# A change to a kernel

A Trainium2 kernel in Tile for eight cores. Each change is traced through the code before it is run; then its result is given, and at the end why.

## The inputs

From the reference program:

~~~python
D_MODEL = 1024
BATCH = 1
SEQ = 512
DEPTH = 2
N_MIXERS = 2
N_HEADS = 16
A_LATENT = 128
A_VHEAD = 64
IDX_HEADS = 8
IDX_DIM = 64
TOPK_MAX = 256
Q_BLOCK = 128
B_KV_HEADS = 2
B_HEAD_DIM = 64
WINDOW = 128
D_FF = ((8 * D_MODEL + 3 * 256 - 1) // (3 * 256)) * 256
REL_BUCKETS = 32
REL_MAX_DIST = 128
EPS = 1e-6
A_SIZES = [N_HEADS * A_LATENT, A_LATENT, IDX_HEADS * IDX_DIM, IDX_DIM, IDX_HEADS]
A_IN = sum(A_SIZES)
B_SIZES = [N_HEADS * B_HEAD_DIM, B_KV_HEADS * B_HEAD_DIM, B_KV_HEADS * B_HEAD_DIM]
B_IN = sum(B_SIZES)
N_A_LAYERS = (DEPTH + 1) // 2
N_B_LAYERS = DEPTH // 2
kernel_name = "hybrid_dsa_swa_sink_t5bias_swiglu"
_drawn_inputs = setup_float32
def setup_float32(seed: int = 0) -> dict:
    key = jax.random.key(0)
    ks = jax.random.split(key, 20)
    f = jnp.float32
    def w(k, shape, fan_in):
        return jax.random.normal(k, shape, f) * (fan_in ** -0.5)
    def gain(k, shape):
        return 1.0 + 0.02 * jax.random.normal(k, shape, f)
    return {
        "x": jax.random.normal(ks[0], (BATCH, SEQ, D_MODEL), f),
        "rel_bias": 0.5 * jax.random.normal(ks[1], (REL_BUCKETS, N_HEADS), f),
        "attn_norm": gain(ks[2], (DEPTH, D_MODEL)),
        "ffn_norm": gain(ks[3], (DEPTH, D_MODEL)),
        "final_norm": gain(ks[4], (D_MODEL,)),
        "a_w_in": w(ks[5], (N_A_LAYERS, D_MODEL, A_IN), D_MODEL),
        "a_latent_norm": gain(ks[6], (N_A_LAYERS, A_LATENT)),
        "a_w_uv": w(ks[7], (N_A_LAYERS, N_HEADS, A_LATENT, A_VHEAD), A_LATENT),
        "a_w_out": w(ks[8], (N_A_LAYERS, N_HEADS * A_VHEAD, D_MODEL), N_HEADS * A_VHEAD),
        "b_w_in": w(ks[9], (N_B_LAYERS, D_MODEL, B_IN), D_MODEL),
        "b_b_in": 0.02 * jax.random.normal(ks[10], (N_B_LAYERS, B_IN), f),
        "b_sinks": 0.5 * jax.random.normal(ks[11], (N_B_LAYERS, N_HEADS), f),
        "b_w_out": w(ks[12], (N_B_LAYERS, N_HEADS * B_HEAD_DIM, D_MODEL), N_HEADS * B_HEAD_DIM),
        "b_b_out": 0.02 * jax.random.normal(ks[13], (N_B_LAYERS, D_MODEL), f),
        "ffn_w_gate_up": w(ks[14], (DEPTH, D_MODEL, 2 * D_FF), D_MODEL),
        "ffn_w_down": w(ks[15], (DEPTH, D_FF, D_MODEL), D_FF),
    }
def setup_float32(seed=0):
    import zlib
    import numpy as np
    out = dict(_drawn_inputs(seed))
    spreads = {}
    factors = {'ffn_norm': 2.842,
     'final_norm': 8.289,
     'a_latent_norm': 6.796,
     'b_b_in': 21.914,
     'b_sinks': 31.51,
     'b_b_out': 18.451}
    for name, (base, spread) in spreads.items():
        noise = np.random.default_rng([zlib.crc32(name.encode()), seed]).standard_normal(out[name].shape)
        drawn = base * np.exp(spread * noise) if base else spread * noise
        out[name] = __import__('jax').numpy.asarray(drawn.astype(out[name].dtype))
    for name, factor in factors.items():
        out[name] = (out[name] * factor).astype(out[name].dtype)
    return out
def setup_inputs():
    return {k: jnp.asarray(v).astype(jnp.bfloat16) for k, v in setup_float32(0).items()}
~~~

## The kernel

This version passes the check below. Parts that the changes do not touch are left out, as marked.

~~~python
import ml_dtypes
import numpy as np
import concourse.bass as bass
from concourse import mybir
G8 = [list(range(8))]
BF = mybir.dt.bfloat16
F32 = mybir.dt.float32
AF = mybir.ActivationFunctionType
ALU = mybir.AluOpType
AX = mybir.AxisListType
NEG = -1e30
DFF_C = 352
EPS = 1e-6
ALL = ("core_a", "core_b", "hbm")
def input_shard_spec():
    return {
        "rel_bias": (None, ALL),
        "a_w_uv": (None, ALL, None, None),
        "a_w_out": (None, ALL, None),
        "b_sinks": (None, ALL),
        "b_w_out": (None, ALL, None),
        "ffn_w_down": (None, ALL, None),
    }
def _bucket(n):
    n = np.maximum(n, 0)
    nf = np.maximum(n, 16).astype(np.float32)
    large = 16 + (np.log(nf / np.float32(16)) / np.float32(np.log(8.0)) * np.float32(16)).astype(np.int32)
    large = np.minimum(large, 31)
    return np.where(n < 16, n, large)
# ... lines 30 to 48 left out
    oh = np.zeros((33, 768), np.float32)
# ... lines 50 to 52 left out
    oh[b, x] = 1.0
# ... lines 54 to 59 left out
class Plan:
    LAT = 0.16
    def __init__(self, slots):
        self.eng = {}
        self.done = {}
        self.slots = {k: [0.0] * n for k, n in slots.items()}
        self.turn = {k: 0 for k in slots}
        self.run_list = []
    def add(self, gen, at=0.0):
        self.run_list.append([gen, None, at])
    def _start(self, rq):
# ... lines 71 to 90 left out
    def _step(self, item, token):
        try:
            item[1] = item[0].send(token)
            item[1]["at"] = item[2]
        except StopIteration:
            self.run_list.remove(item)
    def go(self):
        for it in list(self.run_list):
            self._step(it, None)
        while self.run_list:
            best = None
            for it in self.run_list:
                s = self._start(it[1])
                if s is not None and (best is None or s < best[0]):
                    best = (s, it)
            (t, _), it = best
            rq = it[1]
            end = t
            for e, d in rq["eng"].items():
                self.eng[e] = t + d
                end = max(end, t + d)
            if rq["dma"]:
                end = max(t + 0.55, self.eng.get("dma", 0.0)) + rq["dma"]
                self.eng["dma"] = end
                end += 0.3
            for tag in rq["alloc"]:
                s = self.slots[tag]
                s[self.turn[tag] % len(s)] = None
                rq["held"].append((tag, self.turn[tag] % len(s)))
                self.turn[tag] += 1
            for h in rq["free"]:
# ... lines 122 to 126 left out
            self._step(it, token)
def rq(eng, deps=(), alloc=(), held=None, free=(), sets=None, dma=0.0):
    return dict(eng=eng, deps=deps, alloc=alloc, held=[] if held is None else held, free=free, sets=sets, dma=dma)
def mm(n, cols=128):
    return n * max(0.035, 0.06 * cols / 128)
def act(cols):
    return (cols + 130) / 1200.0
def dve(cols):
    return (cols + 65) / 960.0
def kernel(tc, ins, outs):
    nc = tc.nc
    ins = {k: v[:] for k, v in ins.items()}
    pid = nc.partition_id()
    C = _consts()
    d_eyes = nc.inline_tensor(C["eyes"], name="c_eyes")
    d_sel = nc.inline_tensor(C["sel"], name="c_sel")
    d_cm = nc.inline_tensor(C["cmask"], name="c_cmask")
    d_oh = nc.inline_tensor(C["oh"], name="c_oh")
    line = nc.dram_tensor("bias_line", [2, 768], BF)
    with tc.sbuf_pool(name="w", bufs=1) as wp, tc.sbuf_pool(name="s", bufs=1) as sp, \
            tc.psum_pool(name="pbig", bufs=5) as pbig, tc.psum_pool(name="pdn", bufs=1) as pdn, \
            tc.psum_pool(name="pms", bufs=1) as pms, tc.manual_schedule():
        def big(shape, dt=F32):
            return pbig.tile(shape, dt, name="big", tag="big")
        fpool = tc.sbuf_pool(name="f", bufs=1)
        fp = fpool.__enter__()
        nc.scalar.preload_act_table_set("natural_log_exp_and_others")
        kvh = pid // 4
        xrow = fp.tile([64, 1024], BF, name="xrow")
        xv = ins["x"][0].rearrange("(b r t) d -> b r t d", b=4, r=8)
        eyes = sp.tile([128, 256], BF, name="eyes")
        nc.scalar.dma_start(out=eyes[:], in_=d_eyes[:])
        ident = eyes[:, 0:128]
        anti = eyes[:, 128:256]
        for b in range(4):
            nc.sync.dma_start(out=xrow[16 * b:16 * b + 16, :], in_=xv[b, bass.ds(pid, 1)].rearrange("o t d -> (o t) d"))
        vec = fp.tile([16, 128], BF, name="vec")
        nc.scalar.dma_start(out=vec[:], in_=ins["attn_norm"].rearrange("l (k p) -> (l k) p", p=128))
        win = ins["a_w_in"][0].rearrange("(k p) f -> p k f", p=128)
        w_cq = fp.tile([128, 8, 712], BF, name="w_cq")
        for k in range(0, 8, 2):
            e = nc.sync if k % 4 else nc.scalar
            e.dma_start(out=w_cq[:, k:k + 2], in_=win[:, k:k + 2, 2048:2760])
        rbx = fp.tile([33, 2], BF, name="rbx")
        nc.vector.memset(rbx[32:33, :], NEG)
        ones = sp.tile([128, 128], BF, name="ones")
        nc.vector.memset(ones[:], 1.0)
        epsc = sp.tile([128, 1], F32, name="epsc")
        nc.vector.memset(epsc[:], EPS)
        nc.scalar.dma_start(out=rbx[0:32, :], in_=ins["rel_bias"])
        oh = fp.tile([33, 768], BF, name="oh")
        nc.scalar.dma_start(out=oh[:], in_=d_oh[:])
        self_ = sp.tile([128, 336], F32, name="self")
        nc.scalar.dma_start(out=self_[:], in_=d_sel[:])
        latg = fp.tile([64, 128], BF, name="latg")
        nc.scalar.dma_start(out=latg[:], in_=ins["a_latent_norm"].to_broadcast([64, 128]))
        cmask = sp.tile([112, 256], F32, name="cmask")
        nc.sync.dma_start(out=cmask[:], in_=d_cm[bass.ds(pid, 1)].rearrange("o p f -> (o p) f"))
        w_q = wp.tile([128, 8, 256], BF, name="w_q")
        nc.sync.dma_start(out=w_q[:], in_=win[:, :, bass.ds(pid * 256, 256)])
        vec2 = sp.tile([35, 128], BF, name="vec2")
        w_uv = wp.tile([128, 2, 64], BF, name="w_uv")
        w_ao = wp.tile([128, 1024], BF, name="w_ao")
        w_bq = wp.tile([128, 8, 128], BF, name="w_bq")
        w_bk = wp.tile([128, 8, 2, 64], BF, name="w_bk")
        w_bv = wp.tile([128, 8, 64], BF, name="w_bv")
        sinkb = sp.tile([128, 2], BF, name="sinkb")
        w_bo = wp.tile([128, 1024], BF, name="w_bo")
        w_gu = [wp.tile([128, 8, 2, 384], BF, name=f"w_gu{l}") for l in range(2)]
        w_dn = [wp.tile([128, 3, 1024], BF, name=f"w_dn{l}") for l in range(2)]
        bwin = ins["b_w_in"][0].rearrange("(k p) f -> p k f", p=128)
        kx = sp.tile([128, 8, 64], F32, name="kx")
        kvx = sp.tile([128, 4, 128], BF, name="kvx")
        kvtx = sp.tile([128, 8, 64], BF, name="kvtx")
        hx = sp.tile([128, 8, 8, 64], BF, name="hx")
        mx = sp.tile([128, 7, 256], BF, name="mx")
        rsx = [[sp.tile([128, 8, 8, 16], BF, name=f"rsx{s}_{b}") for b in range(4)] for s in range(4)]
        agx = [[sp.tile([128, 8, 8, 16], BF, name=f"agx{s}_{b}") for b in range(4)] for s in range(3)]
        ox = sp.tile([128, 4, 1024], BF, name="ox")
        outsx = [kx[:], kvx[:], kvtx[:], hx[:], mx[:], ox[:]] + [t[:] for r in rsx for t in r] + [t[:] for r in agx for t in r]
        NS = 5 + 16 + 12 + 4
        with tc.collective(replica_groups=G8, shared_outs=outsx, sems=NS) as cc:
            slot = [0]
            def send(dst, src, acq=None, **kw):
                s = cc.sems[slot[0]]
                slot[0] += 1
                inc = cc.remote_dma_broadcast_einops(dst, src, remote_sem=s, **kw)
                cc.wait_inc(s, inc, acquire=[dst if acq is None else acq])
            qbd = fp.tile([128, 3, 2, 4, 16], F32, name="qbd")
            nc.gpsimd.memset(qbd[:], 0.0)
            selw = fp.tile([128, 3, 208], F32, name="selw")
            nc.gpsimd.memset(selw[:], 0.0)
            nc.gpsimd.memset(vec2[:], 0.0)
            for l in range(2):
                nc.gpsimd.memset(w_gu[l][:, :, :, 352:384], 0.0)
            sm0 = pms.tile([128, 512], F32, name="sm0", tag="sm")
            xps = [big([128, 4, 64], BF) for _ in range(2)]
            for k in range(8):
                nc.tensor.transpose(xps[k // 4][:, k % 4, :], xrow[:, 128 * k:128 * k + 128], ident[0:64, 0:64])
            gps = big([128, 16], BF)
            nc.tensor.transpose(gps[:], vec[:], ident[0:16, 0:16])
            gA = sp.tile([128, 16], F32, name="gA")
            nc.vector.tensor_copy(gA[:], gps[:])
            xg0 = fp.tile([128, 8, 64], F32, name="xg0")
            sq0 = fp.tile([128, 8, 64], BF, name="sq0")
            hh = fp.tile([128, 8, 64], BF, name="hh")
            hl = fp.tile([128, 8, 64], BF, name="hl")
            x0 = fp.tile([128, 8, 64], F32, name="x0")
            hv = [slice(0, 4), slice(4, 8)]
            for i in range(2):
                nc.scalar.activation(sq0[:, hv[i]], xps[i][:], AF.Square)
                nc.vector.tensor_tensor(out=xg0[:, hv[i]], in0=xps[i][:], in1=gA[:, hv[i]].unsqueeze(2).to_broadcast([128, 4, 64]), op=ALU.mult)
            for i in range(2):
                nc.scalar.copy(hh[:, hv[i]], xg0[:, hv[i]])
# ... lines 241 to 244 left out
            def rstd(out, ss, d):
                nc.scalar.activation(out, ss, AF.Ln, scale=1.0 / d, bias=epsc[0:ss.shape[0], 0:1])
                nc.scalar.activation(out, out, AF.Exp, scale=-0.5)
            rs0 = fp.tile([128, 64], F32, name="rs0")
            rstd(rs0[:], ss0, 1024)
            for i in range(2):
                nc.scalar.copy(x0[:, hv[i]], xps[i][:])
            h0 = fp.tile([128, 8, 64], BF, name="h0")
            nc.vector.tensor_tensor(out=h0[:], in0=xg0[:], in1=rs0[:].unsqueeze(1).to_broadcast([128, 8, 64]), op=ALU.mult)
            kps = pdn.tile([72, 64], F32, name="kps", tag="dn")
            qps = [big([128, 64]) for f in range(4)]
# ... lines 256 to 262 left out
            ki = fp.tile([128, 64], F32, name="ki")
            wT = fp.tile([8, 48], F32, name="wT")
# ... lines 265 to 279 left out
            wtmp = fp.tile([128, 3, 16], F32, name="wtmp")
            nc.vector.tensor_tensor(out=wtmp[:], in0=wps2, in1=self_[:, 96:112].unsqueeze(1).to_broadcast([128, 3, 16]), op=ALU.mult)
            csq = fp.tile([64, 128], F32, name="csq")
            css = fp.tile([64, 1], F32, name="css")
            nc.scalar.activation(csq[:], cps[:], AF.Square, accum_out=css[:])
            crs = fp.tile([64, 1], F32, name="crs")
            rstd(crs[:], css[:], 128)
            nc.gpsimd.tensor_copy(selw[:, :, 96:112], wtmp[:])
            kv = fp.tile([64, 128], BF, name="kv")
# ... lines 289 to 291 left out
            kvt = fp.tile([128, 64], BF, name="kvt")
# ... lines 293 to 295 left out
            lsb = fp.tile([2, 768], BF, name="lsb")
# ... lines 297 to 302 left out
            for v in range(2):
                t = sp.tile([128, 2, 256], BF, name=f"hank{v}")
                for h in range(2):
                    base = line[h:h + 1, 384 * v:384 * v + 256]
                    src = bass.AP(base.tensor, base.offset, [[1, 128], [1, 256]])
                    nc.sync.dma_start(out=t[:, h, :], in_=src)
                hank.append(t)
            rw = {}
            for g in (2, 1, 0):
# ... lines 312 to 315 left out
                r = fp.tile([128, 2, n // 2], F32, name=f"rw{g}")
                nc.scalar.activation(r[:, 0], dps[:, 0:n // 2], AF.Relu)
                nc.vector.tensor_scalar(out=r[:, 1], in0=dps[:, n // 2:n], scalar1=0.0, scalar2=None, op0=ALU.max)
                rw[g] = r
            sps = big([112, 256])
# ... lines 321 to 326 left out
            for b in range(4):
                t = sp.tile([128, 8, 16], F32, name=f"xT{b}")
                nc.gpsimd.tensor_copy(t[:], x0[:, :, 16 * b:16 * b + 16])
                xT.append(t)
            kvT = sp.tile([128, 512], BF, name="kvT")
            nc.gpsimd.tensor_copy(kvT[:].rearrange("p (b r t) -> p b r t", r=8, t=16), kvtx[:].rearrange("p r (b t) -> p b r t", b=4))
            fpool.__exit__(None, None, None)
            rpool = tc.sbuf_pool(name="r", bufs=4, reuse_waits="tile")
            rp = rpool.__enter__()
            rpool3 = tc.sbuf_pool(name="r3", bufs=3, reuse_waits="tile")
            rp3 = rpool3.__enter__()
            qB, kB, vB = {}, {}, {}
            for b in range(4):
                qB[b] = sp.tile([128, 2, 128], BF, name=f"qB{b}")
                nc.gpsimd.memset(qB[b][:], 0.0)
            sc = sp.tile([112, 256], F32, name="sc")
            nc.vector.tensor_tensor(out=sc[:], in0=sps[:], in1=cmask[:], op=ALU.add)
            P = Plan({"big": 5, "dn": 1, "sm": 1})
            P.turn["big"] = 0
            gate = [gkv]
            def topk():
                wk = [sp.tile([112, 256], F32, name=f"wk{i}") for i in range(2)]
                srt = sp.tile([112, 128], F32, name="srt")
                cur = sc
                t = 0.0
                for it in range(16):
                    t = yield rq({"DVE": 0.335}, [t])
                    gate[0] = nc.vector.max(out=srt[:, 8 * it:8 * it + 8], in_=cur[:])
                    P.done[f"T{it}"] = t
                    if it < 15:
                        t = yield rq({"DVE": 0.335}, [t])
                        nxt = wk[it % 2]
                        nc.vector.match_replace(out=nxt[:], in_to_replace=srt[:, 8 * it:8 * it + 8], in_values=cur[:], imm_value=-3e38)
                        cur = nxt
                t = yield rq({"DVE": 1.2}, [t])
                srt2 = sp.tile([48, 128], F32, name="srt2")
                nc.vector.tensor_copy(srt2[:], srt[64:112, :])
                mrg = sp.tile([48, 128], F32, name="mrg")
                nc.vector.tensor_tensor(out=mrg[:], in0=srt[0:48, :], in1=srt2[:, ::-1], op=ALU.max)
                thr = sp.tile([112, 1], F32, name="thr")
                nc.vector.memset(thr[:], 0.0)
                nc.vector.tensor_reduce(out=thr[0:48, :], in_=mrg[:], axis=AX.X, op=ALU.min)
                nc.vector.tensor_copy(thr[64:112, :], thr[0:48, :])
                msk = sp.tile([112, 256], BF, name="msk")
                nc.vector.tensor_scalar(out=msk[:], in0=sc[:], scalar1=thr[:, 0:1], scalar2=NEG, op0=ALU.is_lt, op1=ALU.mult)
                t = yield rq({"Pool": 0.1}, [t], dma=0.7, sets="mask")
                send(mx[:], msk[:], repeat="R (x t) f -> S (R t) x f", sizes={"x": 7, "t": 16})
            def gated(out, in_):
                dma = nc.sync.dma_start(out=out, in_=in_)
                tc.add_manual_dep(dma.ins, gate[0].ins.name, mybir.DependencyInfo(mybir.DependencyClass.Sync, mybir.DependencyReason.DATA), reason="pace the weight loads")
            def loads():
                def ffn_parts(l):
                    gv = ins["ffn_w_gate_up"][l].rearrange("(k p) f -> p k f", p=128)
                    for j in range(2):
                        for k in range(0, 8, 4):
                            yield w_gu[l][:, k:k + 4, j, 0:352], gv[:, k:k + 4, bass.ds(pid * 352 + j * 2816, 352)]
                    yield w_dn[l][:, 0:2], ins["ffn_w_down"][l, 0:256].rearrange("(j p) d -> p j d", p=128)
                    yield w_dn[l][0:96, 2], ins["ffn_w_down"][l, 256:352]
                yield rq({"SP": 0.1})
                gated(w_uv[:], ins["a_w_uv"][0].rearrange("h r d -> r h d"))
                gated(w_ao[:], ins["a_w_out"][0])
                smalls = [(vec2[0:16, :], ins["ffn_norm"].rearrange("l (k p) -> (l k) p", p=128)),
                          (vec2[16:24, :], ins["final_norm"].rearrange("(k p) -> k p", p=128)),
                          (vec2[24:32, :], ins["b_b_out"][0].rearrange("(k p) -> k p", p=128)),
                          (vec2[32:33, :], ins["b_b_in"][:, bass.ds(pid * 128, 128)]),
                          (vec2[33:34, 0:64], ins["b_b_in"][:, bass.ds(kvh * 64 + 1024, 64)]),
                          (vec2[33:34, 64:128], ins["b_b_in"][:, bass.ds(kvh * 64 + 1024, 64)]),
                          (vec2[34:35, 0:64], ins["b_b_in"][:, bass.ds(kvh * 64 + 1152, 64)]),
                          (sinkb[:], ins["b_sinks"].to_broadcast([128, 2]))]
                for o, i in smalls:
                    gated(o, i)
                parts = list(ffn_parts(0))
                parts += [(w_bq[:], bwin[:, :, bass.ds(pid * 128, 128)]), (w_bk[:, :, 0, :], bwin[:, :, bass.ds(kvh * 64 + 1024, 64)]),
                          (w_bv[:], bwin[:, :, bass.ds(kvh * 64 + 1152, 64)]), (w_bo[:], ins["b_w_out"][0])]
                parts += list(ffn_parts(1))
                for n, (o, i) in enumerate(parts):
                    yield rq({"SP": 0.1}, [f"T{max(0, min(n - 3, 15))}"] if n >= 3 else [])
                    gated(o, i)
                    if o is parts[7][0]:
                        nc.gpsimd.tensor_copy(w_bk[:, :, 1, :], w_bk[:, :, 0, :])
            gB = sp.tile([128, 35], F32, name="gB")
            bqs = sp.tile([128, 1], F32, name="bqs")
            def small_gains():
                h = []
                t = yield rq({"PE": 0.1}, [3.0], alloc=["big"], held=h)
                ps = big([128, 36], BF)
                nc.tensor.transpose(ps[:, 0:35], vec2[:], ident[0:35, 0:35])
                t = yield rq({"DVE": 0.25}, [t], free=[h], sets="gB")
                nc.vector.tensor_copy(gB[:], ps[:, 0:35])
                nc.vector.tensor_scalar(out=bqs[:], in0=gB[:, 32:33], scalar1=0.125, scalar2=None, op0=ALU.mult)
            def gain(i):
                return gA[:, 8 * i:8 * i + 8] if i < 2 else gB[:, 8 * i - 16:8 * i - 8]
            def scatter(stage, b, yps, t, dn):
                a = rp.tile([128, 8, 8, 16], BF, name="a2a", tag="a2a")
                av = a[:].rearrange("p s d t -> p d s t")
                yv = yps[:].rearrange("p d (s t) -> p d s t", s=8)
                t1 = yield rq({"ACT": act(512)}, [t])
                nc.scalar.copy(av[:, :, 0:4], yv[:, :, 0:4])
                t2 = yield rq({"DVE": dve(512)}, [t], free=[dn])
                nc.vector.tensor_copy(av[:, :, 4:8], yv[:, :, 4:8])
                t = yield rq({"Pool": 0.1}, [t1, t2], dma=0.73)
                send(rsx[stage][b][:], a[:], rearrange="R p S d t -> S p R d t")
                return t
            def residual(stage, b, t, gidx, bias):
                if bias:
                    yield rq({"Pool": 0.3}, ["gB"])
                    nc.gpsimd.tensor_tensor(out=xT[b][:], in0=xT[b][:], in1=gain(5).unsqueeze(2).to_broadcast([128, 8, 16]), op=ALU.add)
                h = []
                t = yield rq({"PE": mm(8)}, [t], alloc=["sm"], held=h)
                ps = pms.tile([128, 160], F32, name="racc", tag="sm")
                acc = ps[:, 0:128].rearrange("p (k t) -> p k t", k=8)
                for r in range(8):
                    nc.tensor.matmul(acc, lhsT=ident, rhs=rsx[stage][b][:, r], start=(r == 0), stop=(r == 7))
                t = yield rq({"DVE": 0.2}, [t])
                x = sp.tile([128, 8, 16], F32, name=f"x{stage}_{b}")
                nc.vector.tensor_tensor(out=x[:], in0=acc, in1=xT[b][:], op=ALU.add)
                xT[b] = x
                t1 = yield rq({"ACT": 0.2}, [t])
                sq = rp.tile([128, 8, 16], BF, name="sq", tag="sq")
                nc.scalar.activation(sq[:], x[:], AF.Square)
                t2 = yield rq({"Pool": 0.35}, [t, "gB"])
                xg = rp.tile([128, 8, 16], F32, name="xg", tag="xg")
                nc.gpsimd.tensor_tensor(out=xg[:], in0=x[:], in1=gain(gidx).unsqueeze(2).to_broadcast([128, 8, 16]), op=ALU.mult)
                t = yield rq({"PE": 8 * 0.03}, [t1])
                for k in range(8):
                    nc.tensor.matmul(ps[:, 128:144], lhsT=ones[:], rhs=sq[:, k, :], start=(k == 0), stop=(k == 7))
                t = yield rq({"ACT": 0.45}, [t], free=[h])
                rs = rp.tile([128, 16], F32, name="rs", tag="rs")
                rstd(rs[:], ps[:, 128:144], 1024)
                t = yield rq({"DVE": 0.2}, [t, t2])
                hb = rp.tile([128, 8, 16], BF, name="hb", tag="hb")
                nc.vector.tensor_tensor(out=hb[:], in0=xg[:], in1=rs[:].unsqueeze(1).to_broadcast([128, 8, 16]), op=ALU.mult)
                return hb, t
            def gather(stage, b, hb, t):
                t = yield rq({"Pool": 0.1}, [t], dma=0.73)
                send(agx[stage][b][:], hb[:], repeat="R p k t -> S p R k t")
                return t
            def softmax(lg, cols, t, cs):
                nm = rp.tile([128, 2], F32, name="nm", tag="nm")
                sm = rp.tile([128, 2], F32, name="sm_", tag="sm_")
                rc = rp.tile([128, 2], F32, name="rc", tag="rc")
                pr = [rp3.tile([128, 520], BF, name=f"pr{h}", tag=f"pr{h}") for h in range(2)]
                dg = [rp3.tile([128, 128], BF, name=f"dg{h}", tag=f"dg{h}") for h in range(2)]
                pt = [rp3.tile([128, 4, 128], BF, name=f"pt{h}", tag=f"pt{h}") for h in range(2)]
# ... lines 471 to 491 left out
            def attn_a(b):
# ... lines 493 to 497 left out
                for h in range(2):
                    for k in range(8):
                        nc.tensor.matmul(qp[:, h, :].rearrange("p (r t) -> p r t", r=8), lhsT=w_q[:, k, 128 * h:128 * h + 128],
                                         rhs=hx[:, :, k, 16 * b:16 * b + 16], start=(k == 0), stop=(k == 7))
                t = yield rq({"ACT": act(256)}, [t], free=[hq])
                qT = sp.tile([128, 2, 128], BF, name=f"qT{b}")
                nc.scalar.mul(qT[:], qp[:], 128.0 ** -0.5)
                hl_ = []
                tl = [0, 0]
                lg = []
                lo = max(0, n - 256)
                tl[0] = yield rq({"PE": mm(2, n) + mm(1, 256)}, [t, "hank"] + (["mask"] if b else []), alloc=["big", "big"], held=hl_)
                for h in range(2):
                    if h:
                        tl[1] = yield rq({"PE": mm(2, n) + mm(1, 256)}, [])
                    lg.append(big([128, 512]))
                    nc.tensor.matmul(lg[h][:, 0:n], lhsT=qT[:, h, :], rhs=kvT[:, 0:n], start=True, stop=False)
                    nc.tensor.matmul(lg[h][:, lo:n], lhsT=anti, rhs=hank[0][:, h, 256 - (n - lo):256], start=False, stop=b == 0)
# ... lines 516 to 520 left out
                oT = [rp3.tile([128, 128], BF, name=f"oT{h}", tag=f"oT{h}") for h in range(2)]
                to = [0, 0]
                for h in range(2):
                    t = yield rq({"PE": mm(nk)}, [tv[h]])
                    for j in range(nk):
                        nc.tensor.matmul(lg[h][:, 0:128], lhsT=kvx[:, j, :], rhs=pt[h][:, j], start=(j == 0), stop=(j == nk - 1))
                    to[h] = yield rq({"ACT": act(128)} if h else {"DVE": dve(128)}, [t])
                    (nc.scalar.copy if h else nc.vector.tensor_copy)(oT[h][:], lg[h][:, 0:128])
                t = yield rq({"PE": mm(2)}, to)
                for h in range(2):
                    nc.tensor.matmul(lg[0][64 * h:64 * h + 64, 256:384], lhsT=w_uv[:, h, :], rhs=oT[h][:], start=True, stop=True)
                t = yield rq({"ACT": act(128)}, [t], free=[hl_])
                ov = rp3.tile([128, 128], BF, name="ov", tag="ov")
                nc.scalar.copy(ov[:], lg[0][:, 256:384])
                dn = []
                t = yield rq({"PE": mm(8)}, [t], alloc=["dn"], held=dn)
                yps = pdn.tile([128, 8, 128], F32, name="yps", tag="dn")
                for d in range(8):
                    nc.tensor.matmul(yps[:, d, :], lhsT=w_ao[:, 128 * d:128 * d + 128], rhs=ov[:], start=True, stop=True)
                return (yield from scatter(0, b, yps, t, dn))
            def ffn(l, b, t):
                ag = agx[2 * l][b]
                hg = []
                ps = []
                tj = [0, 0]
                for f in range(3):
                    tj[0] = yield rq({"PE": mm(8)}, [t], alloc=["big", "big"] if f == 0 else [], held=hg)
                    if f == 0:
                        ps = [big([128, 3, 128]) for _ in range(2)]
                    for k in range(8):
                        nc.tensor.matmul(ps[0][:, f, :].rearrange("p (r t) -> p r t", r=8), lhsT=w_gu[l][:, k, 0, 128 * f:128 * f + 128],
                                         rhs=ag[:, :, k, :], start=(k == 0), stop=(k == 7))
                th = rp3.tile([128, 3, 128], F32, name="th", tag="th")
                t1 = yield rq({"ACT": act(384)}, [tj[0]])
                nc.scalar.activation(th[:], ps[0][:], AF.Exp, scale=-1.0)
                for f in range(3):
                    tj[1] = yield rq({"PE": mm(8)}, [])
                    for k in range(8):
                        nc.tensor.matmul(ps[1][:, f, :].rearrange("p (r t) -> p r t", r=8), lhsT=w_gu[l][:, k, 1, 128 * f:128 * f + 128],
                                         rhs=ag[:, :, k, :], start=(k == 0), stop=(k == 7))
                    if f == 0:
                        t1 = yield rq({"DVE": 0.9 + dve(384)}, [t1])
                        nc.vector.tensor_scalar(out=th[:], in0=th[:], scalar1=1e30, scalar2=1.0, op0=ALU.min, op1=ALU.add)
                        nc.vector.reciprocal(th[:], th[:])
                        sg = rp3.tile([128, 3, 128], F32, name="sg", tag="sg")
                        nc.vector.tensor_tensor(out=sg[:], in0=ps[0][:], in1=th[:], op=ALU.mult)
                t = yield rq({"DVE": dve(384)}, [t1, tj[1]], free=[hg])
                ac = rp3.tile([128, 3, 128], BF, name="ac", tag="ac")
                nc.vector.tensor_tensor(out=ac[:], in0=sg[:], in1=ps[1][:], op=ALU.mult)
                dn = []
                for dd in range(2):
                    tt = yield rq({"PE": mm(12)}, [t], alloc=[] if dd else ["dn"], held=dn)
                    if dd == 0:
                        yps = pdn.tile([128, 8, 128], F32, name="yps", tag="dn")
                    for d in range(4 * dd, 4 * dd + 4):
                        for f in range(3):
                            q = 128 if f < 2 else 96
                            nc.tensor.matmul(yps[:, d, :], lhsT=w_dn[l][0:q, f, 128 * d:128 * d + 128], rhs=ac[0:q, f, :], start=(f == 0), stop=(f == 2))
                return (yield from scatter(1 + 2 * l, b, yps, tt, dn))
            def attn_b(b, t):
                ag = agx[1][b]
                hq = []
                tq = yield rq({"PE": mm(16)}, [t, "gB"], alloc=["big"], held=hq)
                qp = big([128, 4, 128])
                for i, w in enumerate((w_bq, w_bk)):
                    for k in range(8):
                        wl = w[:, k, :] if i == 0 else w[:, k].rearrange("p a d -> p (a d)")
                        nc.tensor.matmul(qp[:, i, :].rearrange("p (r t) -> p r t", r=8), lhsT=wl, rhs=ag[:, :, k, :], start=(k == 0), stop=(k == 7))
                tv = yield rq({"PE": mm(8)}, [])
                for k in range(8):
                    nc.tensor.matmul(qp[0:64, 2, :].rearrange("p (r t) -> p r t", r=8), lhsT=w_bv[:, k, :], rhs=ag[:, :, k, :], start=(k == 0), stop=(k == 7))
                t1 = yield rq({"ACT": 0.2}, [tq])
                nc.scalar.activation(qB[b][0:64, 0, :], qp[0:64, 0, :], AF.Identity, bias=bqs[0:64, 0:1], scale=0.125)
                t2 = yield rq({"DVE": 0.4}, [tq])
                kB[b] = sp.tile([128, 128], BF, name=f"kB{b}")
                nc.vector.tensor_scalar(out=qB[b][64:128, 1, :], in0=qp[64:128, 0, :], scalar1=0.125, scalar2=bqs[64:128, 0:1], op0=ALU.mult, op1=ALU.add)
                nc.vector.tensor_scalar(out=kB[b][:], in0=qp[:, 1, :], scalar1=gB[:, 33:34], scalar2=None, op0=ALU.add)
                t3 = yield rq({"ACT": 0.2}, [tv])
                vt = rp.tile([64, 128], BF, name="vt", tag="vt")
                nc.scalar.activation(vt[:], qp[0:64, 2, :], AF.Identity, bias=gB[0:64, 34:35])
                t3 = yield rq({"PE": 0.06}, [t3])
                nc.tensor.matmul(qp[:, 3, 0:64], lhsT=vt[:], rhs=ident[0:64, 0:64], start=True, stop=True)
                t3 = yield rq({"DVE": 0.15}, [t3], free=[hq], sets=f"kv{b}")
                vB[b] = sp.tile([128, 64], BF, name=f"vB{b}")
                nc.vector.tensor_copy(vB[b][:], qp[:, 3, 0:64])
                kbs = [b] if b == 0 else [b - 1, b]
                o0 = 256 - 128 * len(kbs)
                hl_ = []
                lg = []
                tl = [0, 0]
                for h in range(2):
                    tl[h] = yield rq({"PE": mm(2 * len(kbs)) + 0.03}, [t1, t2] + ([f"kv{b - 1}"] if b else []), alloc=[] if h else ["big", "big"], held=hl_)
                    lg.append(big([128, 512]))
                    for kb in kbs:
                        c0 = 128 * (kb - b + 1)
                        nc.tensor.matmul(lg[h][:, c0:c0 + 128], lhsT=qB[b][:, h, :], rhs=kB[kb][:], start=True, stop=False)
                        nc.tensor.matmul(lg[h][:, c0:c0 + 128], lhsT=anti, rhs=hank[1][:, h, c0:c0 + 128], start=False, stop=True)
                    nc.tensor.matmul(lg[h][:, 256:257], lhsT=ident, rhs=sinkb[:, h:h + 1], start=True, stop=True)
                pt, tv = yield from softmax(lg, slice(o0, 257), tl, [128 * (kb - b + 1) for kb in kbs])
                t = yield rq({"PE": mm(2 * len(kbs))}, tv + [t3])
                for h in range(2):
                    for i, kb in enumerate(kbs):
                        nc.tensor.matmul(lg[0][64 * h:64 * h + 64, 384:512], lhsT=vB[kb][:], rhs=pt[h][:, i], start=(i == 0), stop=(i == len(kbs) - 1))
                t = yield rq({"ACT": act(128)}, [t], free=[hl_])
                ov = rp3.tile([128, 128], BF, name="ov", tag="ov")
                nc.scalar.copy(ov[:], lg[0][:, 384:512])
                dn = []
                t = yield rq({"PE": mm(8)}, [t], alloc=["dn"], held=dn)
                yps = pdn.tile([128, 8, 128], F32, name="yps", tag="dn")
# ... lines 630 to 632 left out
            def final(b, h, t):
# ... lines 634 to 638 left out
                orow = rp3.tile([16, 1024], BF, name="orow", tag="orow")
                t1 = yield rq({"ACT": act(512)}, [t])
                nc.scalar.copy(orow[:, 0:512], fps[0][:].rearrange("p k d -> p (k d)"))
                t2 = yield rq({"DVE": dve(512)}, [t], free=[hf])
                nc.vector.tensor_copy(orow[:, 512:1024], fps[1][:].rearrange("p k d -> p (k d)"))
                t = yield rq({"Pool": 0.1}, [t1, t2], dma=0.73)
                send(ox[:, b, :], orow[:], repeat="R t f -> S (R t) f")
                yield rq({"SP": 0.1}, [t])
                nc.sync.dma_start(out=outs[0][0, 128 * b:128 * b + 128, :], in_=ox[:, b, :])
            def chain(b):
                t = yield from attn_a(b)
# ... lines 650 to 671 left out
~~~

## The check

Each version is built for the chip and then run in the instruction-level simulator with its race detector on. The run must end, and the outputs must be finite and agree with the reference within bounds. A version can fail by a data race, a semaphore race, a deadlock, NaN or inf, wrong values, a read of memory that it has not written, or a refusal by the build. The simulator fills memory that was never written with NaN and refuses most reads of bytes that still belong to an earlier tile. Tile gives a tile its slot at its first write; tiles of one tag take their slots in the order in which the code first writes them, while other ready work may be reordered; a deadlock over slots is found when the kernel is built.

## Change 1, to the kernel above

~~~diff
--- before.py
+++ after.py
@@ -155,35 +155,38 @@
         xrow = fp.tile([64, 1024], BF, name="xrow")
         xv = ins["x"][0].rearrange("(b r t) d -> b r t d", b=4, r=8)
         eyes = sp.tile([128, 256], BF, name="eyes")
+        vec = fp.tile([16, 128], BF, name="vec")
+        win = ins["a_w_in"][0].rearrange("(k p) f -> p k f", p=128)
+        w_cq = fp.tile([128, 8, 712], BF, name="w_cq")
+        rbx = fp.tile([33, 2], BF, name="rbx")
+        oh = fp.tile([33, 768], BF, name="oh")
+        self_ = sp.tile([128, 336], F32, name="self")
+        latg = fp.tile([64, 128], BF, name="latg")
+        cmask = sp.tile([112, 256], F32, name="cmask")
+        w_q = wp.tile([128, 8, 256], BF, name="w_q")
+        def load_cq(e, k):
+            e.dma_start(out=w_cq[:, k:k + 2], in_=win[:, k:k + 2, 2048:2760])
         nc.scalar.dma_start(out=eyes[:], in_=d_eyes[:])
+        for b in range(4):
+            nc.sync.dma_start(out=xrow[16 * b:16 * b + 16, :], in_=xv[b, bass.ds(pid, 1)].rearrange("o t d -> (o t) d"))
+        load_cq(nc.scalar, 0)
+        nc.scalar.dma_start(out=vec[:], in_=ins["attn_norm"].rearrange("l (k p) -> (l k) p", p=128))
+        load_cq(nc.sync, 2)
+        load_cq(nc.scalar, 4)
+        load_cq(nc.sync, 6)
+        nc.sync.dma_start(out=self_[:], in_=d_sel[:])
+        nc.sync.dma_start(out=w_q[:], in_=win[:, :, bass.ds(pid * 256, 256)])
+        nc.sync.dma_start(out=cmask[:], in_=d_cm[bass.ds(pid, 1)].rearrange("o p f -> (o p) f"))
+        nc.sync.dma_start(out=latg[:], in_=ins["a_latent_norm"].to_broadcast([64, 128]))
+        nc.sync.dma_start(out=rbx[0:32, :], in_=ins["rel_bias"])
+        nc.sync.dma_start(out=oh[:], in_=d_oh[:])
         ident = eyes[:, 0:128]
         anti = eyes[:, 128:256]
-        for b in range(4):
-            nc.sync.dma_start(out=xrow[16 * b:16 * b + 16, :], in_=xv[b, bass.ds(pid, 1)].rearrange("o t d -> (o t) d"))
-        vec = fp.tile([16, 128], BF, name="vec")
-        nc.scalar.dma_start(out=vec[:], in_=ins["attn_norm"].rearrange("l (k p) -> (l k) p", p=128))
-        win = ins["a_w_in"][0].rearrange("(k p) f -> p k f", p=128)
-        w_cq = fp.tile([128, 8, 712], BF, name="w_cq")
-        for k in range(0, 8, 2):
-            e = nc.sync if k % 4 else nc.scalar
-            e.dma_start(out=w_cq[:, k:k + 2], in_=win[:, k:k + 2, 2048:2760])
-        rbx = fp.tile([33, 2], BF, name="rbx")
         nc.vector.memset(rbx[32:33, :], NEG)
         ones = sp.tile([128, 128], BF, name="ones")
         nc.vector.memset(ones[:], 1.0)
         epsc = sp.tile([128, 1], F32, name="epsc")
         nc.vector.memset(epsc[:], EPS)
-        nc.scalar.dma_start(out=rbx[0:32, :], in_=ins["rel_bias"])
-        oh = fp.tile([33, 768], BF, name="oh")
-        nc.scalar.dma_start(out=oh[:], in_=d_oh[:])
-        self_ = sp.tile([128, 336], F32, name="self")
-        nc.scalar.dma_start(out=self_[:], in_=d_sel[:])
-        latg = fp.tile([64, 128], BF, name="latg")
-        nc.scalar.dma_start(out=latg[:], in_=ins["a_latent_norm"].to_broadcast([64, 128]))
-        cmask = sp.tile([112, 256], F32, name="cmask")
-        nc.sync.dma_start(out=cmask[:], in_=d_cm[bass.ds(pid, 1)].rearrange("o p f -> (o p) f"))
-        w_q = wp.tile([128, 8, 256], BF, name="w_q")
-        nc.sync.dma_start(out=w_q[:], in_=win[:, :, bass.ds(pid * 256, 256)])
         vec2 = sp.tile([35, 128], BF, name="vec2")
         w_uv = wp.tile([128, 2, 64], BF, name="w_uv")
         w_ao = wp.tile([128, 1024], BF, name="w_ao")
@@ -371,20 +374,25 @@
                 nc.vector.tensor_scalar(out=msk[:], in0=sc[:], scalar1=thr[:, 0:1], scalar2=NEG, op0=ALU.is_lt, op1=ALU.mult)
                 t = yield rq({"Pool": 0.1}, [t], dma=0.7, sets="mask")
                 send(mx[:], msk[:], repeat="R (x t) f -> S (R t) x f", sizes={"x": 7, "t": 16})
-            def gated(out, in_):
+            inflight = [gkv]
+            def gated(out, in_, after=None):
                 dma = nc.sync.dma_start(out=out, in_=in_)
-                tc.add_manual_dep(dma.ins, gate[0].ins.name, mybir.DependencyInfo(mybir.DependencyClass.Sync, mybir.DependencyReason.DATA), reason="pace the weight loads")
+                g = inflight[-2] if len(inflight) > 1 else inflight[0]
+                if after is None:
+                    g = gkv
+                else:
+                    inflight.append(dma)
+                tc.add_manual_dep(dma.ins, g.ins.name, mybir.DependencyInfo(mybir.DependencyClass.Sync, mybir.DependencyReason.DATA), reason="pace the weight loads")
             def loads():
                 def ffn_parts(l):
                     gv = ins["ffn_w_gate_up"][l].rearrange("(k p) f -> p k f", p=128)
                     for j in range(2):
                         for k in range(0, 8, 4):
                             yield w_gu[l][:, k:k + 4, j, 0:352], gv[:, k:k + 4, bass.ds(pid * 352 + j * 2816, 352)]
-                    yield w_dn[l][:, 0:2], ins["ffn_w_down"][l, 0:256].rearrange("(j p) d -> p j d", p=128)
+                    yield w_dn[l][:, 0:1], ins["ffn_w_down"][l, 0:128].rearrange("(j p) d -> p j d", p=128)
+                    yield w_dn[l][:, 1:2], ins["ffn_w_down"][l, 128:256].rearrange("(j p) d -> p j d", p=128)
                     yield w_dn[l][0:96, 2], ins["ffn_w_down"][l, 256:352]
                 yield rq({"SP": 0.1})
-                gated(w_uv[:], ins["a_w_uv"][0].rearrange("h r d -> r h d"))
-                gated(w_ao[:], ins["a_w_out"][0])
                 smalls = [(vec2[0:16, :], ins["ffn_norm"].rearrange("l (k p) -> (l k) p", p=128)),
                           (vec2[16:24, :], ins["final_norm"].rearrange("(k p) -> k p", p=128)),
                           (vec2[24:32, :], ins["b_b_out"][0].rearrange("(k p) -> k p", p=128)),
@@ -392,18 +400,20 @@
                           (vec2[33:34, 0:64], ins["b_b_in"][:, bass.ds(kvh * 64 + 1024, 64)]),
                           (vec2[33:34, 64:128], ins["b_b_in"][:, bass.ds(kvh * 64 + 1024, 64)]),
                           (vec2[34:35, 0:64], ins["b_b_in"][:, bass.ds(kvh * 64 + 1152, 64)]),
-                          (sinkb[:], ins["b_sinks"].to_broadcast([128, 2]))]
+                          (sinkb[:], ins["b_sinks"].to_broadcast([128, 2])),
+                          (w_uv[:], ins["a_w_uv"][0].rearrange("h r d -> r h d")), (w_ao[:], ins["a_w_out"][0])]
                 for o, i in smalls:
                     gated(o, i)
                 parts = list(ffn_parts(0))
                 parts += [(w_bq[:], bwin[:, :, bass.ds(pid * 128, 128)]), (w_bk[:, :, 0, :], bwin[:, :, bass.ds(kvh * 64 + 1024, 64)]),
                           (w_bv[:], bwin[:, :, bass.ds(kvh * 64 + 1152, 64)]), (w_bo[:], ins["b_w_out"][0])]
                 parts += list(ffn_parts(1))
+                t = 4.0
                 for n, (o, i) in enumerate(parts):
-                    yield rq({"SP": 0.1}, [f"T{max(0, min(n - 3, 15))}"] if n >= 3 else [])
-                    gated(o, i)
-                    if o is parts[7][0]:
-                        nc.gpsimd.tensor_copy(w_bk[:, :, 1, :], w_bk[:, :, 0, :])
+                    t = yield rq({"SP": 1.5}, [t])
+                    gated(o, i, 1)
+                t = yield rq({"Pool": 0.6}, [t + 3])
+                nc.gpsimd.tensor_copy(w_bk[:, :, 1, :], w_bk[:, :, 0, :])
             gB = sp.tile([128, 35], F32, name="gB")
             bqs = sp.tile([128, 1], F32, name="bqs")
             def small_gains():
@@ -559,9 +569,14 @@
                         nc.tensor.matmul(ps[1][:, f, :].rearrange("p (r t) -> p r t", r=8), lhsT=w_gu[l][:, k, 1, 128 * f:128 * f + 128],
                                          rhs=ag[:, :, k, :], start=(k == 0), stop=(k == 7))
                     if f == 0:
-                        t1 = yield rq({"DVE": 0.9 + dve(384)}, [t1])
-                        nc.vector.tensor_scalar(out=th[:], in0=th[:], scalar1=1e30, scalar2=1.0, op0=ALU.min, op1=ALU.add)
-                        nc.vector.reciprocal(th[:], th[:])
+                        t1 = yield rq({"DVE": 0.28}, [t1])
+                        nc.vector.tensor_scalar(out=th[:], in0=th[:], scalar1=1e18, scalar2=None, op0=ALU.min)
+                    elif f == 1:
+                        t1 = yield rq({"ACT": 2 * act(384)}, [t1])
+                        nc.scalar.activation(th[:], th[:], AF.Ln, bias=1.0)
+                        nc.scalar.activation(th[:], th[:], AF.Exp, scale=-1.0)
+                    else:
+                        t1 = yield rq({"DVE": dve(384)}, [t1])
                         sg = rp3.tile([128, 3, 128], F32, name="sg", tag="sg")
                         nc.vector.tensor_tensor(out=sg[:], in0=ps[0][:], in1=th[:], op=ALU.mult)
                 t = yield rq({"DVE": dve(384)}, [t1, tj[1]], free=[hg])
~~~

### Trace

1. Hunks in order.
 - Hunk 1: input tiles are declared earlier. Their loads are reordered, and `self_`, `latg`, `rbx` and `oh` move from the scalar queue to the sync queue.
 - Hunk 2: `gated` paces against `inflight` (a list of DMAs) instead of `gate[0]`. The down weights load in three pieces, so `ffn_parts` yields seven entries instead of six.
 - Hunk 3: `w_uv` and `w_ao` move to the end of `smalls`. The parts loop steps by modelled time (`t = 4.0`, `SP` 1.5) instead of by `T…` marks. The copy into `w_bk[:, :, 1, :]` moves from inside the loop to after it, behind `[t + 3]`.
 - Hunk 4: in `ffn`, the sigmoid becomes a clamp, then `Ln`, then `Exp`, spread over f = 0, 1, 2. Tags `th` and `sg`, one bank of `ps[0]`.

2. Hunk 1: does any load lose its tile or source? `win` is defined before `load_cq`. `load_cq` is called with k = 0, 2, 4, 6, which covers 8 of 8 chunks of columns 2048:2760 (712 wide). `w_q`, `cmask`, `latg`, `rbx[0:32]`, `oh`, `self_`, `vec` and `eyes` each still have one load, and `xrow` has four loads of 16 rows, 64 in all. `rbx[32:33]` is still memset, on a partition the DMA does not touch. All of these are plain copies without a cast, which SP may issue. The readers come later in the code, and Tile derives their waits from tile accesses, not from the queue. This closes.

3. Hunk 2, `gated`. Smalls are called with `after=None`, so g = `gkv`. The first part has `inflight = [gkv]`, so g = `gkv`, and d0 is appended. The second part has length 2, so `inflight[-2]` is `gkv`, and d1 is appended. The third part sees [gkv, d0, d1], so g = d0. The last part (n = 17) waits for d15. Each edge goes from an earlier instruction to a later one, so the manual edges alone make no cycle. `gkv` was already the initial `gate[0]`, and it is used with the same `.ins.name`. At most two paced loads are in flight, which the DMA semaphore rule does not trouble because Tile assigns the counts.

4. Shapes of the split down loads. `w_dn[l][:, 0:1]` is [128, 1, 1024], and rows 0:128 rearranged with p = 128 give j = 1, so [128, 1, 1024]. Rows 128:256 go to index 1, and rows 256:352 go to 96 partitions of index 2. `ffn` reads q = 96 rows for f = 2. Every byte read is covered.

5. Order of code against the Plan. `go` resumes the generator whose request starts earliest, and instructions are created in that order. Under `manual_schedule` a reader resumed before a writer stands ahead of it in the program. The question is therefore when each weight write is created, compared with its first reader.
 The parts number 7 + 4 + 7 = 18. Index 7 is `w_bq`, 8 is `w_bk`, 9 is `w_bv`, 10 is `w_bo`, and 11 to 17 are layer 1. With `t = 4.0` and 1.5 per step, part n cannot start before 4 + 1.5n:
 - n = 0: 4.0.
 - n = 3: 8.5, the last of `w_gu[0]`.
 - n = 6: 13.0, the last of `w_dn[0]`.
 - n = 8: 16.0, `w_bk` half 0.
 - n = 10: 19.0.
 - n = 17: 29.5, and its token is at least 31.
 The copy then asks for `[t + 3]`, at least 34. `_start` is left out, but its use in `go` (compare starts, advance `eng`) supports this reading.

6. Who else writes half 1 of `w_bk`? Only `nc.gpsimd.tensor_copy(w_bk[:, :, 1, :], w_bk[:, :, 0, :])`. The load is `w_bk[:, :, 0, :]`, and the printed code has no memset of `w_bk`. Who reads it? `attn_b` forms `wl = w[:, k].rearrange("p a d -> p (a d)")`, both halves, 128 columns, as `lhsT` of the key matmul. Its request is `rq({"PE": mm(16)}, [t, "gB"], alloc=["big"], held=hq)`. Neither "gB" nor t stands for the copy, and the copy sets no mark. Nothing in the Plan holds `attn_b(0)` behind the copy; only model time could.

7. Model time of `attn_b(0)`, from printed costs. Chain 0 does not need "mask" (`["mask"] if b else []`).
 - `attn_a(0)`: q projection 16 matmuls, about 0.96; the scale on ACT 0.32; logits about 0.3; softmax (partly left out) a few units; PV, `w_uv`, copies and down about 1.2. That is roughly 5 to 6.
 - `scatter`: 0.6 for the copies, then 0.55 + 0.73 + 0.3 for the transfer, so about 2.2.
 - `residual`: 0.48 + 0.2 + 0.35 + 0.24 + 0.45 + 0.2, about 2.
 - `gather`: about 1.6. Sum so far about 11.5.
 - `ffn(0, 0)`: six groups of mm(8) at 0.48 = 2.9, the tail about 1, down 24 × 0.06 = 1.44, so about 5.5; then scatter 2.2, residual 2, gather 1.6.
 The sum is about 23, against at least 34 for the copy. Contention after the mask (topk's requests keep DVE busy for 31 × 0.335 + 1.2, about 11.6, then the send) can add some units, since chains 1 to 3 then use PE. A further 11 units of delay on the leading chain is not suggested by the printed requests. Starting offsets (`at`) and parts of `chain` are left out, so the exact figure stays open.

8. Consequence if `attn_b(0)` is created first. The matmul reads `w_bk[:, k, 1, :]` with no earlier write in the program. Tile sees only a later writer, so it gives the copy a wait on the reader and never the reverse. Half 1 of the stationary operand then holds bytes nobody wrote, and key rows 64:128 in `qp[:, 1, :]` come from them. The old code placed the copy right after the `w_bk` load, paced by T4, about 3 units in.

9. Other readers of late loads. `w_gu[0]` has floors up to 8.5 and `ffn(0, 0)` starts near 11.5. `w_dn[0]` has floors up to 13.0 and down comes near 15. `w_bq`, `w_bk` half 0 and `w_bv` have floors up to 17.5, before about 23. `w_gu[1]` and `w_dn[1]` have floors up to 29.5, and `ffn(1, 0)` follows `attn_b(0)` by its softmax, scatter, residual and gather, near 33. Counted from these floors, the margins are thin but positive, unlike the copy's.

10. Hunk 4. `min 1e18` keeps `th` at most 1e18. `Ln(th + 1)` is at most 41.4, and `Exp(-that)` is the sigmoid. Per the Trainium skill, ScalarE computes func(scale·in + bias), and `natural_log_exp_and_others` holds both functions, so the preloaded set serves. The ULP error is far below bf16. `sg` reads `ps[0]` before `free=[hg]`, while PE writes `ps[1]`, another tile and so another bank. The zero pad columns give g = 0, so `sg` = 0. In-place `th` reads and writes are ordered by Tile. `bias=1.0` is an immediate, which that page lists as a form of bias. This closes.

11. Weighing. Reordered loads, pacing edges, split shapes and the new sigmoid all hold. The copy into the second half of `w_bk` stands behind a floor near 34 in the Plan, while its first reader is estimated near 23 and names no dependency on it. The likely first failure is a key matmul in `attn_b(0)` reading never-written SBUF; NaN would be its follow-on. What remains uncertain is the left-out start offsets.

Verdict before the run: it reads memory that it has not written, or goes out of bounds (chance of passing: 20 in 100).

### Result

The version read memory that it had not written, or went out of bounds.

~~~text
concourse.bass_interp.WorkerFailure: Worker process crashed during simulation: 1 (exit code 1), 2 (exit code 1), 3 (exit code 1), 4 (exit code 1), 5 (exit code 1), 6 (exit code 1), 7 (exit code 1), 8 (exit code 1)
Worker 1 raised RuntimeError: Attempt to read data for sbuf tensor w_bk_157 (id: 22) accessed memory that's partially uninitialized
(The other workers' errors are in this exception's `raised`, and on stderr.)
~~~

## Trying a fix

Steps 6 to 8 found this fault. The message's `w_bk_157`, partially uninitialized, is the two-half tile `w_bk`: the key matmul of `attn_b` reads both halves, and the copy that fills half 1 stands behind `[t + 3]` without a mark that the reader names.

~~~diff
--- before.py
+++ after.py
@@ -411,8 +411,9 @@
                 t = 4.0
                 for n, (o, i) in enumerate(parts):
-                    t = yield rq({"SP": 1.5}, [t])
+                    t = yield rq({"SP": 1.5}, [t], sets=f"L{n}")
                     gated(o, i, 1)
-                t = yield rq({"Pool": 0.6}, [t + 3])
-                nc.gpsimd.tensor_copy(w_bk[:, :, 1, :], w_bk[:, :, 0, :])
+                    if n == 10:
+                        yield rq({"Pool": 0.6}, [t], sets="wbk")
+                        nc.gpsimd.tensor_copy(w_bk[:, :, 1, :], w_bk[:, :, 0, :])
             gB = sp.tile([128, 35], F32, name="gB")
             bqs = sp.tile([128, 1], F32, name="bqs")
@@ -555,5 +556,5 @@
                 tj = [0, 0]
                 for f in range(3):
-                    tj[0] = yield rq({"PE": mm(8)}, [t], alloc=["big", "big"] if f == 0 else [], held=hg)
+                    tj[0] = yield rq({"PE": mm(8)}, [t, f"L{11 * l + 3}"], alloc=["big", "big"] if f == 0 else [], held=hg)
                     if f == 0:
                         ps = [big([128, 3, 128]) for _ in range(2)]
@@ -585,5 +586,5 @@
                 dn = []
                 for dd in range(2):
-                    tt = yield rq({"PE": mm(12)}, [t], alloc=[] if dd else ["dn"], held=dn)
+                    tt = yield rq({"PE": mm(12)}, [t, f"L{11 * l + 6}"], alloc=[] if dd else ["dn"], held=dn)
                     if dd == 0:
                         yps = pdn.tile([128, 8, 128], F32, name="yps", tag="dn")
@@ -596,5 +597,5 @@
                 ag = agx[1][b]
                 hq = []
-                tq = yield rq({"PE": mm(16)}, [t, "gB"], alloc=["big"], held=hq)
+                tq = yield rq({"PE": mm(16)}, [t, "gB", "wbk"], alloc=["big"], held=hq)
                 qp = big([128, 4, 128])
                 for i, w in enumerate((w_bq, w_bk)):
~~~

The mark "wbk" places the copy, and the loads with n = 7 to 10, ahead of every `attn_b`. Marks L3, L6, L14 and L17 do the same for the `ffn` weights, which rested on thin margins. The loader needs no mark from the chains, so no cycle arises in the Plan. The risks are that the left-out `_start` treats an unset mark differently from "gB", and a changed order of slots. Both look small, though the new sigmoid's values are still untested. Chance of passing: 86 in 100.

The patched version passed the check.

The run bears out that the copy must be created ahead of `attn_b`. It does not separate the mark from the copy's earlier place, whose floor near 22.3 already lies below the estimated 23. The patched version was not run on a chip. The patch cures the fault, but gives up the copy's place after all parts and its `[t + 3]`, and makes `attn_b` wait for the request of `w_bo`, which its first matmuls do not need. No run tested the `ffn` marks alone. `w_uv` and `w_ao` still reach `attn_a` without a printed mark.

## Why change 1 failed

Tile derives a wait from the order in which the code creates accesses: a read created before the only write of its bytes waits for nothing, and only the write is held. `go` sets that order by modelled time, so a reader that names no mark may come first. Before the change `attn_b` named none either; the copy's early place, directly after its load at n = 7 behind `T4`, protected it.

A chip would be harmed: key rows 64:128, used by head 1, would come from stale bytes with no error.

The trace in hindsight. The verdict before the run was right, and steps 6 to 8 decided it. Step 7 has two false numbers. "logits about 0.3": the two heads have a request each, `mm(2, n) + mm(1, 256)`, at least 0.07 + 0.12, so at least 0.38 together. "0.48 + 0.2 + 0.35 + 0.24 + 0.45 + 0.2": the matmuls on `sq` wait for `t1` (ACT 0.2), not for Pool's 0.35, so the path is 1.77. Neither moves 23 near 34.

Step 7 rested on left-out softmax, `n`, `chain` and start offsets, and step 9's margins on its estimate. The patched version puts marks in place of the margins for the `ffn` and `attn_b` weights, so its pass does not prove them. It keeps the new sigmoid and bears out step 10's conclusion in the simulator. There the largest `Ln` is ln(1e18), 41.45, so "at most 41.4" is slightly too low; nothing rests on it.

To carry over. When modelled time sets the order in which the code creates accesses and the only write of some bytes is moved, look for a named dependency between it and the first reader. Where there is none, compare the earliest creation times of the two.
